# A change to a kernel

A Trainium2 kernel in raw Bass. Each change is traced through the code before it is run; then its result is given, and at the end why.

## The inputs

From the reference program:

~~~python
D_MODEL = 1024
BATCH = 1
SEQ = 512
DEPTH = 2
DIL_GROUPS = ((128, 1), (512, 4), (2048, 16))
N_GROUPS = 3
A_HEADS = 8
A_HEAD_DIM = 64
A_WIDTH = N_GROUPS * A_HEADS * A_HEAD_DIM
A_OUT = A_HEADS * A_HEAD_DIM
ROT_DIM = A_HEAD_DIM // 4
ROPE_THETA = 500000.0
ATT_BLOCK = 128
NEG_INF = -1e30
R_HEADS = 4
R_KEY_DIM = 128
R_VAL_DIM = 256
R_QK = R_HEADS * R_KEY_DIM
R_V = R_HEADS * R_VAL_DIM
R_CHUNK = 128
R_ROT_BASE = 10000.0
D_FF = 4 * D_MODEL
NORM_EPS = 1e-6
_SIZES = (A_WIDTH, A_WIDTH, A_WIDTH, R_QK, R_QK, R_V, R_V, D_MODEL, D_MODEL)
D_IN = sum(_SIZES)
SPLIT_POINTS = tuple(sum(_SIZES[:i + 1]) for i in range(len(_SIZES) - 1))
kernel_name = "dilated_attn_retention_gated_hybrid"
_drawn_inputs = setup_inputs
def setup_inputs(seed: int = 0) -> dict:
    key = jax.random.key(seed)
    ks = jax.random.split(key, 10)
    f32 = jnp.float32
    def w(k, shape, fan_in):
        return jax.random.normal(k, shape, f32) * (fan_in ** -0.5)
    def gain(k, shape):
        return 1.0 + 0.05 * jax.random.normal(k, shape, f32)
    return {
        "x": jax.random.normal(ks[0], (BATCH, SEQ, D_MODEL), f32),
        "mix_norm": gain(ks[1], (DEPTH, D_MODEL)),
        "w_in": w(ks[2], (DEPTH, D_MODEL, D_IN), D_MODEL),
        "w_a": w(ks[3], (DEPTH, A_OUT, D_MODEL), A_OUT),
        "w_b": w(ks[4], (DEPTH, R_V, D_MODEL), R_V),
        "w_o": w(ks[5], (DEPTH, D_MODEL, D_MODEL), D_MODEL),
        "ffn_norm": gain(ks[6], (DEPTH, D_MODEL)),
        "w_up": w(ks[7], (DEPTH, D_MODEL, D_FF), D_MODEL),
        "w_down": w(ks[8], (DEPTH, D_FF, D_MODEL), D_FF),
        "final_norm": gain(ks[9], (D_MODEL,)),
    }
def setup_inputs(seed=0):
    import zlib
    import numpy as np
    out = dict(_drawn_inputs(seed))
    spreads = {}
    factors = {}
    for name, (base, spread) in spreads.items():
        noise = np.random.default_rng([zlib.crc32(name.encode()), seed]).standard_normal(out[name].shape)
        drawn = base * np.exp(spread * noise) if base else spread * noise
        out[name] = __import__('jax').numpy.asarray(drawn.astype(out[name].dtype))
    for name, factor in factors.items():
        out[name] = (out[name] * factor).astype(out[name].dtype)
    return out
~~~

## The kernel

This version passes the check below. Parts that the changes do not touch are left out, as marked.

~~~python
from contextlib import ExitStack
import concourse.bass as bass
from concourse import mybir
P = 128
F32 = mybir.dt.float32
F32R = mybir.dt.float32r
BF16 = mybir.dt.bfloat16
ALU = mybir.AluOpType
ACT = mybir.ActivationFunctionType
EPS = 1e-6
HALVES = (slice(0, 1024), slice(1024, 2048))
SHUFFLE = [(i + 8 if i < 8 else i - 8) if i < 16 else i for i in range(32)]
# ... lines 13 to 16 left out
def trunk(nc, a):
    S = a["x"].shape[1]
    D = a["x"].shape[2]
    DEPTH = a["w_in"].shape[0]
    KT = D // P
    TB = S // P
# ... lines 23 to 87 left out
    with ExitStack() as ctx:
# ... lines 89 to 92 left out
        def sem(name):
            return ctx.enter_context(nc.semaphore(name))
        ident = sb("ident", [P, P], F32)
        ones = sb("ones", [P, P], F32)
# ... lines 97 to 102 left out
        rstd = sb("rstd", [P, 2 * TB], F32)
# ... lines 104 to 123 left out
        rstd_all = sb("rstd_all", [P, S], F32)
# ... lines 125 to 127 left out
        top = {}
        def at(scope, name, shape, dt):
            off = top.get(scope, zone0)
            n = 2 if dt == BF16 else 4
            for d in shape[1:]:
                n *= d
            top[scope] = off + -(-n // 32) * 32
            return nc.alloc_sbuf_tensor_at(name, shape, dt, offset=off)
# ... lines 136 to 139 left out
        top["square_hi"] = top["P"]
        top["qkR_hi"] = x_at + 6 * 4 * S
        top["qkR_lo"] = top["P"]
# ... lines 143 to 149 left out
        top["square_lo"] = top["P"]
# ... lines 151 to 161 left out
        rows = decay[0:2 * 2 * TB, 0:P]
        square_hi = at("square_hi", "square_hi", [P, S], F32R)
        square_lo = at("square_lo", "square_lo", [P, S], F32R)
        m_hi = at("G", "m_hi", [P, KT, S], F32R)
        m_lo = at("G", "m_lo", [P, KT, S], F32R)
        z_hi = at("G", "z_hi", [P, KT, S], F32R)
        z_lo = at("G", "z_lo", [P, KT, S], F32R)
        pad = top["G"]
        y_hi = at("G", "y_hi", [P, KA, S], F32R)
        y_lo = at("G", "y_lo", [P, KA, S], F32R)
        top["G"] += 4608
        sB = at("G", "sB", [P, 2, S], F32)
        sA1 = at("G", "sA1", [P, 2, S], F32)
        top["G"] += 512
        sA0 = at("G", "sA", [P, 2, S], F32)
        sA = [sA0, sA1, sA0, sA0]
        a_sets = [None] * SETS
        for r in (1, 2, 0):
            a_sets[r] = (at("M", f"a_hi{r}", [P, 4, 2 * P], F32R), at("M", f"a_lo{r}", [P, 4, 2 * P], F32R))
        acc = [at("M", "acc0", [P, TB, S], F32), tables]
        us = [at("M", f"u{i}", [P, KT, S], F32) for i in range(2)]
        spare = us[(CH - 2) % 2]
        spare_parts = [spare[:, 4 * i:4 * i + 4, :].rearrange("p k c -> p (k c)") for i in range(2)]
        spares = {6: spare_parts[0], 4: spare_parts[0], 7: spare_parts[1]}
        assert top["M"] == pad
        top["res_lo"], top["res_hi"] = zone0, zone0 + 3 * KT * S * 4
        res_hi = at("res_hi", "res_hi", [P, KT, S], F32R)
        res_lo = at("res_lo", "res_lo", [P, KT, S], F32R)
        top["N"] = pad
        ssum = at("N", "ssum", [P, S], F32)
        sq = at("N", "sq", [P, 2, S], F32)
        diag = at("N", "diag", [P, TB, P], F32)
        hn = at("N", "hn", [P, 2, S], F32)
        relu = at("N", "relu", [P, 2, S], F32)
        gh = [at("N", f"gh{i}", [P, 2048], F32) for i in range(2)]
        fdiag = at("N", "fdiag", [P, KT, P], F32)
        ssum_a = [sq[:].rearrange("p a (b c) -> p (a b) c", b=2), hn[:].rearrange("p a (b c) -> p (a b) c", b=2)]
        g_all = x[:, 0:2, :]
        top["T"] = pad + 8192
        vT_hi = at("T", "vT_hi", [P, 2, TB - 1, RV], F32R)
        vT_lo = at("T", "vT_lo", [P, 2, TB - 1, RV], F32R)
        vT_last = at("T", "vT_last", [P, 2, RV], F32)
        x_nat = at("X", "x_nat", [P, TB, D], F32)
        for k_, v_ in top.items():
            assert v_ <= nc.sbuf_usable_end, (k_, v_, nc.sbuf_usable_end)
        pj = [ps(f"pj{i}", S) for i in range(2)]
        sc = ps("sc", 2 * S)
        pt = ps("pt", 2 * S)
        yr = ps("yr", 2 * S)
        yo, rb = yr[:, 0:S], yr[:, S:2 * S]
        sigR = [qkR[:, 0, :], prob[:, 0, :]]
        sqR = [qkR[:, 1, :], prob[:, 1, :]]
        root = prob[:, 1, :]
        xbank = [sc[:, 0:S], sc[:, S:2 * S], pt[:, 0:S], pt[:, S:2 * S]]
        tbank = [yo, rb, pj[0][:], pj[1][:]]
        ybank = [yo, pj[0][:], pj[1][:], rb]
        zbank = [yo, rb, pt[:, 0:S], pt[:, S:2 * S]]
        wbank = [sc[:, 0:S], sc[:, S:2 * S], pj[0][:], pj[1][:]]
        def vbanks(l, g):
            return ((xbank, ybank), (zbank, wbank))[l > 0][g % 2]
        spread_bank = [rb if l == 0 else sc[:, 0:S] for l in range(DEPTH)]
        mean_bank = [(rb if l == 0 else pj[1])[:, 0:TB] for l in range(DEPTH)]
        def dbank(c, i):
            return pt if i in (5, 3) else (yr, sc)[(c + (i == 2)) % 2]
        turn_bank = [sc[:, 0:S], sc[:, S:2 * S], pj[0][:], pj[1][:],
                     pt[:, 0:S], pt[:, S:2 * S], pj[0][:], pj[1][:]]
        gains_in = sem("gains_in")
        mask_in = sem("mask_in")
        ident_in = sem("ident_in")
        tables_in = sem("tables_in")
        tables_done = sem("tables_done")
        const_set = sem("const_set")
        X_PIECES = ((0, 1), (1, 2), (2, 4), (4, 6), (6, 8))
        x_in = [sem(f"x_in{i}") for i in range(len(X_PIECES))]
        first_in = [sem(f"first_in{i}") for i in range(2)]
        half_in = sem("half_in")
        half_turned = sem("half_turned")
        half_copied = sem("half_copied")
        half_scaled = sem("half_scaled")
        half_split = sem("half_split")
        first_hi = sem("first_hi")
        first_lo = sem("first_lo")
        x_spilled = sem("x_spilled")
        x_back = sem("x_back")
        x_turned = sem("x_turned")
        x_init = sem("x_init")
        gain_set = sem("gain_set")
        pairs_open = sem("pairs_open")
        landed = [sem(f"landed{i}") for i in range(2)]
        hi_done = sem("hi_done")
        lo_done = sem("lo_done")
        mm_done = sem("mm_done")
        bank_free = [sem(f"bank_free{i}") for i in range(2)]
        sq_done = sem("sq_done")
        sum_done = sem("sum_done")
        mean_done = sem("mean_done")
        std_done = sem("std_done")
        rstd_done = sem("rstd_done")
        diag_done = sem("diag_done")
        spread_done = sem("spread_done")
        rstd_all_done = sem("rstd_all_done")
        rstd_sent = sem("rstd_sent")
        rstd_res = sem("rstd_res")
        total_done = sem("total_done")
        mean_sq = sem("mean_sq")
        hn_done = sem("hn_done")
        h_hi_done = sem("h_hi_done")
        h_ready = sem("h_ready")
        res_done = sem("res_done")
        v_done = sem("v_done")
        v_out = sem("v_out")
        rot_swap = sem("rot_swap")
        rot_sin = sem("rot_sin")
        rot_cos = sem("rot_cos")
        rot_out = sem("rot_out")
        att_qk = sem("att_qk")
        att_masked = sem("att_masked")
        att_exp = sem("att_exp")
        att_turned = sem("att_turned")
        att_probT = sem("att_probT")
        att_pv = sem("att_pv")
        u_out = sem("u_out")
        stats_sent = sem("stats_sent")
        other_in = sem("other_in")
        share_diff = sem("share_diff")
        share_exp = sem("share_exp")
        share_step = sem("share_step")
        share_done = sem("share_done")
        rows_turned = sem("rows_turned")
        rows_out = sem("rows_out")
        rows_sent = sem("rows_sent")
        share_in = sem("share_in")
        u_scaled = sem("u_scaled")
        y_done = sem("y_done")
        y_hi_done = sem("y_hi_done")
        y_ready = sem("y_ready")
        decay_in = sem("decay_in")
        st_mm = sem("st_mm")
        st_out = sem("st_out")
        key_hi = sem("key_hi")
# ... lines 302 to 372 left out
        rstd_scratch = nc.dram_tensor("rstd_scratch", [S, 1], F32, kind="Internal").ap()
# ... lines 374 to 380 left out
        def _(sp):
# ... lines 382 to 391 left out
                        sp.sem_inc(opens, 1)
                    sp.dma_start(dst, src).then_inc(landed[i], 16)
            def pair(v, *ts):
                d = raw[:].rearrange("p (o k c) -> p o k c", o=2, c=P)
                return [(d[:, o], v[:, :, t, :]) for o, t in enumerate(ts)]
            def cols(v, t):
                d = raw[:].rearrange("p (k c) -> p k c", k=KT)
                return [(d[:, m:m + 4, :], v[:, m:m + 4, t, :]) for m in (0, 4)]
            def half_unit(n, v, t):
                d = raw[:].rearrange("p (k c) -> p k c", k=KT)
                sp.wait_ge(lo_done, (n - 1) * 2 + 1 + UNIT_CREDIT)
                sp.dma_start(d[:, 0:KA, :], v[:, 0:KA, t, :]).then_inc(landed[0], 16)
                sp.wait_ge(lo_done, (n - 1) * 2 + 2 + UNIT_CREDIT)
                sp.sem_inc(landed[1], 16)
            for l in range(0, DEPTH):
                def value_weights(g):
                    t = COL_VR // (4 * P) + VR_AT.index(g) if g in VR_AT else 2 * GROUPS + V_GROUP[g]
                    for u in range(V_U):
                        d = raw[:].rearrange("p (k c) -> p k c", k=4)
                        n = l * LU + V0 + g * V_U + u
                        for i in range(2):
                            sp.wait_ge(lo_done, raw_before(n) * 2 + i + 1 + UNIT_CREDIT)
                            k = k_order(l)[4 * u + 2 * i]
                            if n == 0 and i == 0:
                                x_piece(1)
                                sp.dma_start(d[:, 1:2, :], w_in_v[l, :, 1:2, t, :]).then_inc(first_in[1], 16)
                                x_piece(2)
                                sp.sem_inc(landed[0], 16)
                                continue
                            sp.dma_start(d[:, 2 * i:2 * i + 2, :],
                                         w_in_v[l, :, k:k + 2, t, :]).then_inc(landed[i], 16)
                            if n == 0:
                                x_piece(3)
                                x_piece(4)
                def residues_of_rstd():
                    sp.wait_ge(rstd_done, l + 1)
                    sp.dma_start(rstd_scratch.rearrange("(b p) c -> p b c", p=P), rstd[:, 0:TB].unsqueeze(2),
                                 allow_slow_non_contiguous=True).then_inc(rstd_sent, 16)
                    sp.wait_ge(rstd_sent, l * 16 + 16)
                    sp.dma_start(rstd[:, TB:2 * TB], rstd_scratch.rearrange("(p r) c -> p (r c)", r=TB)).then_inc(rstd_res, 16)
                def x_out():
                    sp.wait_ge(h_ready, (2 * l + 1) * KT)
                    sp.dma_start(x_scratch, x[:]).then_inc(x_spilled, 16)
                def x_again():
                    sp.wait_ge(y_done, (l + 1) * PAIRS + 1)
                    sp.wait_ge(x_spilled, l * 16 + 16)
                    sp.dma_start(x[:], x_scratch).then_inc(x_back, 16)
                def vR_away(r):
                    sp.wait_ge(v_out, (l * VG + VR_AT[r] + 2) * TB)
                    h2 = slice(2 * r, 2 * r + 2)
                    sp.dma_start(vr_hi_scratch[:, h2], vT_hi[:].bitcast(F32).rearrange("p e b c -> p e (b c)")).then_inc(vr_sent, 16)
                    sp.dma_start(vr_lo_scratch[:, h2], vT_lo[:].bitcast(F32).rearrange("p e b c -> p e (b c)")).then_inc(vr_sent, 16)
                    sp.dma_start(vr_last_scratch[:, h2], vT_last[:]).then_inc(vr_sent, 16)
                def vR_back(i):
                    J = l * PAIRS + i
                    sp.wait_ge(vr_sent, (l + 1) * 96)
                    sp.wait_ge(rstd_all_done, 2 * l + 1)
                    sp.wait_ge(ret_mm, 2 * J + 2)
                    sp.dma_start(vR_hi[:].bitcast(F32).rearrange("p b c -> p (b c)"), vr_hi_scratch[:, i]).then_inc(vr_in, 16)
                    sp.dma_start(vR_lo[:].bitcast(F32).rearrange("p b c -> p (b c)"), vr_lo_scratch[:, i]).then_inc(vr_in, 16)
                    sp.dma_start(vR_last[:], vr_last_scratch[:, i]).then_inc(vr_in, 16)
                value_weights(0)
                value_weights(1)
                residues_of_rstd()
                value_weights(2)
                vR_away(0)
                value_weights(3)
                vR_away(1)
                value_weights(4)
                x_out()
                sp.wait_ge(rot_out, l * 8 * PAIRS + 1)
                sp.dma_start(tables[:], a["tables"]).then_inc(tables_in, 16)
                def first_four(n, v, i):
                    loads = [(n + g, v[l], PAIRS * g + i, PAIRS * (GROUPS + g) + i) for g in range(GROUPS)]
                    return loads + [(n + 3, v[l], COL_QR // P + i, COL_QR // P + RH + i)]
                def load_pair(n, v, t0, t1, opens=None):
                    load(n, pair(v, t0, t1), opens)
                def last_one(i):
                    load(l * LU + P0 + i * P_U + 4, cols(w_in_u[l], COL_GR // 256 + i))
                    sp.wait_ge(st_out, (l * PAIRS + i) * TB + 1)
                    sp.dma_start(decay[:], a["decay"][i]).then_inc(decay_in, 16)
                    vR_back(i)
                def exchange(J):
                    sp.wait_ge(att_exp, J * 16 + 16)
                    sp.dma_start(scratch.rearrange("(p r) c -> p r c", r=TB),
                                 stats[:, TB:2 * TB].rearrange("p b w h -> p b (w h)")).then_inc(stats_sent, 16)
                    sp.wait_ge(stats_sent, J * 16 + 16)
                    sp.dma_start(other[:].rearrange("p b w h -> p b (w h)"),
                                 scratch.rearrange("(b p) c -> p b c", p=P)).then_inc(other_in, 16)
                def spread_rows(J):
                    sp.wait_ge(rows_out, J + 1)
                    sp.dma_start(row_scratch.rearrange("r (b p) -> (r b) p", p=P), rows).then_inc(rows_sent, 16)
                    sp.wait_ge(rows_sent, J * 16 + 16)
                    by_head = row_scratch.rearrange("(w h) s -> h w s", h=2)
                    for hh in range(2):
                        src = by_head[hh].unsqueeze(0).to_broadcast([DH, 2, S])
                        sp.dma_start(spread_share[hh * DH:(hh + 1) * DH], src).then_inc(share_in, 16)
                for g, args in enumerate(first_four(l * LU + P0, w_in_t, 0)):
                    load_pair(*args, opens=pairs_open if g == 0 else None)
                for i in range(0, PAIRS - 1):
# ... lines 492 to 570 left out
        def _(act):
            nc.scalar.dma_start(ident[:], a["ident"]).then_inc(ident_in, 16)
            nc.scalar.dma_start(raw[:, 0:512].unsqueeze(1), w_in_v[0, :, 0:1, 2 * GROUPS, :]).then_inc(first_in[0], 16)
            nc.scalar.dma_start(gains[:], a["gains"]).then_inc(gains_in, 16)
            act.wait_ge(const_set, 4)
            nc.scalar.copy(warm[:], eps[:])
            def hi_halves(n, s):
                for i, c in enumerate(HALVES):
                    act.wait_ge(landed[i], raw_no(n) * 16 + 16)
                    nc.scalar.copy(w_hi[s][:, c], raw[:, c]).then_inc(hi_done, 1)
            def hi_sum(l, c, i, n):
                if c == CH - 1 and i in spares:
                    act.wait_ge(spare_added[i == 7], {6: 2 * l + 1, 4: 2 * l + 2, 7: l + 1}[i] * 16)
                    for h in HALVES:
                        nc.scalar.copy(w_hi[n % 2][:, h], spares[i][:, h]).then_inc(hi_done, 1)
# ... lines 586 to 592 left out
                for h in HALVES:
                    nc.scalar.copy(w_hi[n % 2][:, h], gh[slot][:, h]).then_inc(hi_done, 1)
# ... lines 595 to 602 left out
            def square(J, k):
                if k >= 2:
                    act.wait_ge(sum_done, J * (KT - 1) + max(k - 2, 1))
                nc.scalar.activation(sq[:, k % 2, :], x[:, k, :], ACT.Square).then_inc(sq_done, 1)
            def split(J, k):
                act.wait_ge(hn_done, J * KT + k + 1)
                nc.scalar.copy(h_hi[:, k, :], hn[:, k % 2, :]).then_inc(h_hi_done, 1)
            def by_residues(l, j):
                k = k_order(l)[j]
                act.wait_ge(h_ready, l * 2 * KT + j + 1)
                nc.scalar.copy(res_hi[:, k, :].rearrange("p (r m) -> p r m", r=4), by_residue(h_hi[:, k, :]))
                nc.scalar.copy(res_lo[:, k, :].rearrange("p (r m) -> p r m", r=4),
# ... lines 615 to 618 left out
            def x_copy(k):
                act.wait_ge(x_turned, k + 1)
                nc.scalar.copy(x[:, k, :], tbank[k % 4]).then_inc(x_init, 1)
# ... lines 622 to 624 left out
            def hi_half(n, i):
                act.wait_ge(landed[i], raw_no(n) * 16 + 16)
                nc.scalar.copy(w_hi[n % 2][:, HALVES[i]], raw[:, HALVES[i]]).then_inc(hi_done, 1)
            A, B = slice(0, 2 * P), slice(2 * P, 4 * P)
            act.wait_ge(half_turned, 1)
            nc.scalar.copy(x[:, 0, A], tbank[0][:, A]).then_inc(half_copied, 1)
            act.wait_ge(x_turned, 1)
            nc.scalar.copy(x[:, 0, B], tbank[2][:, B]).then_inc(x_init, 1)
            act.wait_ge(first_in[0], 16)
            nc.scalar.copy(w_hi[0][:, 0:512], raw[:, 0:512]).then_inc(first_hi, 1)
            act.wait_ge(half_scaled, 1)
            nc.scalar.copy(h_hi[:, 0, A], hn[:, 0, A]).then_inc(half_split, 1)
            act.wait_ge(hn_done, 1)
            nc.scalar.copy(h_hi[:, 0, B], hn[:, 0, B]).then_inc(h_hi_done, 1)
            act.wait_ge(first_in[1], 16)
            nc.scalar.copy(w_hi[0][:, 512:1024], raw[:, 512:1024]).then_inc(hi_done, 1)
# ... lines 641 to 656 left out
            for l in range(0, DEPTH):
# ... lines 658 to 662 left out
                def vR_high(r):
                    act.wait_ge(rstd_done, l + 1)
                    if r == 1:
                        act.wait_ge(vr_sent, (2 * l + 1) * 48)
                    for b in range(TB - 1):
                        act.wait_ge(v_done, (l * VG + VR_AT[r]) * (TB - 1) + b + 1)
                        nc.scalar.activation(vT_hi[:, :, b, :],
                                             vbanks(l, VR_AT[r])[b].rearrange("p (e c) -> p e c", e=2), ACT.Copy,
                                             scale=rstd[:, b:b + 1]).then_inc(vr_hi, 1)
# ... lines 672 to 683 left out
                def rot_in(i, u, o):
# ... lines 685 to 687 left out
                    if u < GROUPS:
                        nc.scalar.copy(rot[:], pj[o][:]).then_inc(bank_free[o], 1)
                    else:
                        nc.scalar.copy(rot[:], pj[o][:])
                        nc.scalar.copy(swp[0:64, :], pj[o][64:128, :])
                        nc.scalar.copy(swp[64:128, :], pj[o][0:64, :]).then_inc(bank_free[o], 1)
# ... lines 694 to 701 left out
                def probT_out(J, j):
# ... lines 703 to 708 left out
                    nc.scalar.copy(probTs[j][:, :, c],
# ... lines 710 to 713 left out
                def rows_copy(J):
                    act.wait_ge(rows_turned, J + 1)
                    nc.scalar.copy(rows, yo[0:2 * 2 * TB, 0:P]).then_inc(rows_out, 1)
                def key_high(J, o):
                    act.wait_ge(rot_out, J * 8 + 6 + o + 1 + 1)
                    act.wait_ge(x_spilled, l * 16 + 16)
                    nc.scalar.copy(qkR_hi[:, o, :], qkR[:, o, :]).then_inc(key_hi, 1)
                def st_high(J, j):
                    act.wait_ge(st_out, J * TB + ST_ORDER.index(j) + 1 + 1)
                    w = S - j * P
                    nc.scalar.copy(ST_hi[:, st0[j]:st0[j] + w], swp[:, 0:w]).then_inc(st_hi, 1)
                def ret_square(J, e):
                    act.wait_ge(ret_out, J * 2 + e + 1)
                    nc.scalar.activation(sqR[e], rb, ACT.Square).then_inc(ret_sq, 1)
# ... lines 728 to 730 left out
                def ret_hi(J):
                    act.wait_ge(ret_sum, J + 1)
                    nc.scalar.copy(square_hi[:], sqR[0]).then_inc(ret_sum_hi, 1)
                def ret_root(J):
                    act.wait_ge(ret_mean, J + 1)
                    nc.scalar.activation(root, rb, ACT.Sqrt, bias=eps[:], scale=1.0 / RV).then_inc(ret_std, 1)
# ... lines 737 to 791 left out
                def split_z(ks):
                    for k in ks:
                        nc.scalar.copy(z_hi[:, k, :], z[:, k, :]).then_inc(split_hi, 1)
                def y_split(j):
                    act.wait_ge(y_done, l * PAIRS + j + 1 + 1)
                    nc.scalar.copy(y_hi[:, j, :], y[:, j, :]).then_inc(y_hi_done, 1)
                gate("B", 0, 0)
                act.wait_ge(att_pv, last * 2 + 2)
                act.wait_ge(z_done, l * KT + KT - 2)
                split_z(range(0, 6))
                ret_root(last)
                rows_copy(last)
                ahead(l, G0, G_U, 0, 2)
                gate("B", 0, 1)
                gate("A", 1, 0)
                act.wait_ge(z_done, l * KT + KT)
                split_z(range(6, 8))
                gate("A", 1, 1)
                ahead(l, G0, G_U, 0, 3)
                for j in range(PAIRS):
                    y_split(j)
                for j in range(5, 16):
                    ahead(l, G0, G_U, 0, j - 1)
                    k, p = GATES[j - 1]
                    if k in "AB":
                        gate(k, p, 0)
                        gate(k, p, 1)
                ahead(l, G0, G_U, 3, 3)
                def added(u, o, count):
                    act.wait_ge(bank_free[o], count + BANK_CREDIT)
                for u in range(4):
                    ahead(l, O0, O_U, 0, u)
                    for o in range(2):
                        added(u, o, l * LQ + O0 - P0 + u + 1)
                        square(2 * l + 1, 2 * u + o)
                        split(2 * l + 1, 2 * u + o)
                def relu_out(c, u, o):
                    tile = (l * CH + c) * 8 + 2 * u + o
                    act.wait_ge(mm_done, m_unit(l, "U", c, u) * 2 + o + 1 + MM_CREDIT)
                    if tile >= 2:
                        act.wait_ge(u_done, tile - 1)
                    nc.scalar.activation(relu[:, o, :], pj[o][:], ACT.Relu).then_inc(bank_free[o], 1)
                def a_high(c, i):
                    p, w = d_no(c, i), us[c % 2]
                    if p >= SETS:
                        act.wait_ge(mm_done, m_unit(l, "D", *D_SEQ[p - SETS]) * 2 + 2 + MM_CREDIT)
                    if i in (1, 2, 4):
                        act.wait_ge(u_done, (l * CH + c) * 8 + (4 if i == 1 else 8))
                        src = w[:, 0:4, 0:2 * P] if i == 1 else w[:, 4:8, 0:2 * P] if i == 2 else w[:, 4:8, 2 * P:4 * P]
                    else:
                        act.wait_ge(a_sum, (l * CH + c) * 4 + {5: 1, 6: 2, 3: 3, 7: 4}[i])
                        src = ssum_a[i in (6, 7)]
                    nc.scalar.copy(a_sets[p % SETS][0][:], src).then_inc(a_hi_done, 1)
                def weights_high(j):
                    n = l * LU + M0 + j
                    act.wait_ge(mm_done, n * 2 - 2 + MM_CREDIT)
                    if j < len(M_SEQ):
                        kind, c, i = M_SEQ[j]
                        if kind == "D" and not plain(c, i):
                            hi_sum(l, c, i, n)
                            return
                    hi_halves(n, n % 2)
                def x_keep(i0):
                    for i in range(4):
                        act.wait_ge(x_natural, i0 + i + 1)
                        b, hf = (i0 + i) // 2, i % 2
                        nc.scalar.copy(acc[hf][:, b, :], xbank[i]).then_inc(x_kept, 1)
                def gains_keep():
                    for i in range(2):
                        act.wait_ge(g_spread, i + 1)
                        nc.scalar.copy(g_all[:, i, :], (yo, rb)[i]).then_inc(g_kept, 1)
# ... lines 863 to 880 left out
                def f_half(b):
                    act.wait_ge(f_rstd, b)
                    act.wait_ge(f_gain, 1)
                    nc.scalar.activation(acc[1][:, b, :], acc[1][:, b, :], ACT.Copy,
                                         scale=rstd[:, b:b + 1]).then_inc(f_last, 1)
# ... lines 886 to 918 left out
                if not last_layer:
                    def added_tile(j):
                        k = k_order(l + 1)[j]
                        act.wait_ge(hn_done, (2 * l + 2) * KT + j + 1)
                        nc.scalar.copy(h_hi[:, k, :], hn[:, j % 2, :]).then_inc(h_hi_done, 1)
                        if j >= 2:
                            act.wait_ge(sum_done, (2 * l + 2) * (KT - 1) + max(j - 2, 1))
# ... lines 926 to 935 left out
        def _(pool):
            nc.gpsimd.memset(ones[:], 1.0).then_inc(const_set, 1)
# ... lines 938 to 977 left out
        def _(dve):
# ... lines 979 to 988 left out
            def lo_half(n, s, i, src=raw):
                s, c = n % 2, HALVES[i]
                dve.wait_ge(hi_done, n * 2 + i + 1)
                nc.vector.tensor_tensor(w_lo[s][:, c], src[:, c], w_hi[s][:, c], ALU.subtract).then_inc(lo_done, 1)
# ... lines 993 to 1001 left out
            def add_square(J, k):
                dve.wait_ge(sq_done, J * KT + k + 1)
                if k > 1:
                    dve.wait_ge(sum_done, J * (KT - 1) + k - 1)
                nc.vector.tensor_tensor(ssum[:], sq[:, 0, :] if k == 1 else ssum[:], sq[:, k % 2, :],
                                        ALU.add).then_inc(sum_done, 1)
            def split(J, j, k=None):
                k = j if k is None else k
                dve.wait_ge(h_hi_done, J * KT + j + 1)
                nc.vector.tensor_tensor(h_lo[:, k, :], hn[:, j % 2, :], h_hi[:, k, :],
                                        ALU.subtract).then_inc(h_ready, 1)
# ... lines 1013 to 1017 left out
            def rms(i):
                dve.wait_ge(std_done, i + 1)
                nc.vector.reciprocal(rstd[:, 0:TB], std[:]).then_inc(rstd_done, 1)
                dve.wait_ge(rstd_done, i + 1)
            def rms_diag(l):
                for b in range(TB):
                    mm = nc.vector.tensor_scalar(diag[:, b, :], ident[:], rstd[:, b:b + 1], None, ALU.mult)
                mm.then_inc(diag_done, 1)
            def rms_spread(l):
                dve.wait_ge(spread_done, l + 1)
                nc.vector.tensor_copy(rstd_all[:], spread_bank[l]).then_inc(rstd_all_done, 1)
                dve.wait_ge(rstd_all_done, 2 * l + 1)
            def rms_squared(l):
                dve.wait_ge(total_done, l + 1)
                nc.vector.tensor_scalar(rstd_all[:], rb, 1.0 / D, EPS, ALU.mult, ALU.add).then_inc(mean_sq, 1)
                dve.wait_ge(mean_sq, l + 1)
                nc.vector.reciprocal(rstd_all[:], rstd_all[:]).then_inc(rstd_all_done, 1)
                dve.wait_ge(rstd_all_done, 2 * l + 2)
# ... lines 1036 to 1045 left out
            nc.vector.tensor_tensor(w_lo[0][:, 0:512], raw[:, 0:512], w_hi[0][:, 0:512],
                                    ALU.subtract).then_inc(first_lo, 1)
            split(0, 0)
            dve.wait_ge(hi_done, 1)
            nc.vector.tensor_tensor(w_lo[0][:, 512:1024], raw[:, 512:1024], w_hi[0][:, 512:1024],
                                    ALU.subtract).then_inc(lo_done, 1)
# ... lines 1052 to 1069 left out
            for l in range(0, DEPTH):
# ... lines 1071 to 1076 left out
                for g in range(VG):
                    if g > 0:
                        lo(l * LU + V0 + g * V_U + 2, 0)
                    for b in range(TB):
# ... lines 1081 to 1084 left out
                        if g not in VR_AT:
# ... lines 1086 to 1089 left out
                            nc.vector.tensor_scalar(vA[:, b, w * AW:(w + 1) * AW], vbanks(l, g)[b],
                                                    rstd[:, at_:at_ + 1], None, ALU.mult).then_inc(v_out, 1)
# ... lines 1092 to 1096 left out
                        if b < TB - 1:
                            dve.wait_ge(vr_hi, (2 * l + r) * (TB - 1) + b + 1)
                            nc.vector.scalar_tensor_tensor(
                                out=vT_lo[:, :, b, :], in0=by_head, scalar=rstd[:, b:b + 1], in1=vT_hi[:, :, b, :],
                                op0=ALU.mult, op1=ALU.subtract).then_inc(v_out, 1)
                        else:
                            nc.vector.tensor_scalar(vT_last[:], by_head, rstd[:, b:b + 1], None,
# ... lines 1104 to 1108 left out
                for i in range(4):
                    mm = nc.vector.tensor_tensor(tables[:, i, :], tables[:, i, :], rstd_all[:], ALU.mult)
# ... lines 1111 to 1158 left out
                def shares_begin(J):
# ... lines 1160 to 1163 left out
                    nc.vector.tensor_tensor(share[:, :, 0, :], least[:], own[:, :, 0, :], ALU.subtract).then_inc(share_diff, 1)
                    nc.vector.tensor_tensor(share[:, :, 1, :], least[:], res[:, :, 0, :], ALU.subtract).then_inc(share_diff, 1)
                def shares_end(J):
# ... lines 1167 to 1175 left out
                    nc.vector.tensor_tensor(share, share, least[:].unsqueeze(2).to_broadcast([P, TB, 2, 2]),
# ... lines 1177 to 1188 left out
                def st_decayed(J, j):
# ... lines 1190 to 1194 left out
                    nc.vector.tensor_tensor(dst, rb[:, ST_BANK[j]:ST_BANK[j] + w], decay[:, 0:w], ALU.mult).then_inc(st_out, 1)
                def key_low(J, o):
                    dve.wait_ge(key_hi, J * 2 + o + 1)
                    nc.vector.tensor_tensor(qkR_lo[:, o, :], qkR[:, o, :], qkR_hi[:, o, :],
                                            ALU.subtract).then_inc(key_lo, 1)
                def st_low(J, j):
                    w = S - j * P
                    dve.wait_ge(st_hi, J * (TB - 1) + j + 1)
                    nc.vector.tensor_tensor(ST_lo[:, st0[j]:st0[j] + w], swp[:, 0:w], ST_hi[:, st0[j]:st0[j] + w],
                                            ALU.subtract).then_inc(st_lo, 1)
# ... lines 1205 to 1207 left out
                def ret_copy(i, e):
                    dve.wait_ge(ret_mm, (l * PAIRS + i) * 2 + e + 1 + 2)
                    nc.vector.tensor_scalar(z_of(i, e), rb, 1.0, None, ALU.mult).then_inc(ret_out, 1)
                def gate_scale(i, o):
                    dve.wait_ge(mm_done, (l * LU + P0 + i * P_U + 4) * 2 + o + 1 + MM_CREDIT)
                    nc.vector.tensor_tensor(silu[:, o, :], pj[o][:], rstd_all[:], ALU.mult).then_inc(bank_free[o], 1)
# ... lines 1214 to 1219 left out
                def ret_lo(J):
                    dve.wait_ge(ret_sum_hi, J + 1)
                    nc.vector.tensor_tensor(square_lo[:], sqR[0], square_hi[:], ALU.subtract).then_inc(ret_sum_lo, 1)
# ... lines 1223 to 1289 left out
                def gate(k, p, o):
# ... lines 1291 to 1295 left out
                    nc.vector.tensor_tensor(dst[:, o, :], pj[o][:], rstd_all[:], ALU.mult).then_inc(bank_free[o], 1)
                attend(PAIRS - 1, (lambda: gate("A", 0, 0), lambda: gate("A", 0, 1)))
                def split_z(ks):
                    for k in ks:
                        dve.wait_ge(split_hi, l * KT + k + 1)
                        nc.vector.tensor_tensor(z_lo[:, k, :], z[:, k, :], z_hi[:, k, :],
                                                ALU.subtract).then_inc(split_done, 1)
                def y_split(j):
                    dve.wait_ge(y_hi_done, l * PAIRS + j + 1)
                    nc.vector.tensor_tensor(y_lo[:, j, :], y[:, j, :], y_hi[:, j, :],
                                            ALU.subtract).then_inc(y_ready, 1)
                def merge(p):
# ... lines 1308 to 1324 left out
                    for o in range(2):
# ... lines 1326 to 1330 left out
                        nc.vector.tensor_tensor(ml, sA[p][:, o, :], mh, ALU.subtract).then_inc(m_ready, 1)
# ... lines 1332 to 1341 left out
                split_z(range(6, 8))
                gate("A", 1, 1)
                y_sum(PAIRS - 1)
                lo(g0 + 4, 0)
                y_split(0)
                dve.wait_ge(gate_sigmoid, l * 16 + 4)
                dve.wait_ge(mm_done, (g0 + 3) * 2 + 1 + MM_CREDIT)
                nc.vector.tensor_tensor(sB[:, 0, :], pj[0][:], sB[:, 0, :], ALU.mult).then_inc(bank_free[0], 1)
                for j in range(1, PAIRS):
                    y_split(j)
                merge(0)
                lo(g0 + 6, 0)
                gate("B", 1, 0)
                gate("B", 1, 1)
                lo(g0 + 7, 1)
                for p in range(1, 3):
                    merge(p)
                    for u, k in ((1, "A"), (2, "B")):
                        lo(g0 + (p + 1) * G_U + u, u % 2)
                        gate(k, p + 1, 0)
                        gate(k, p + 1, 1)
                    lo(g0 + (p + 1) * G_U + 3, 1)
                merge(3)
                def x_add(n, t, o):
                    dve.wait_ge(mm_done, n * 2 + o + 1 + MM_CREDIT)
                    nc.vector.tensor_tensor(x[:, t, :], pj[o][:], x[:, t, :], ALU.add).then_inc(bank_free[o], 1)
                dve.wait_ge(gain_set, l + 1)
                dve.wait_ge(x_back, l * 16 + 16)
                for u in range(4):
                    lo(l * LU + O0 + u + 1, (u + 1) % 2)
                    for o in range(2):
                        x_add(l * LU + O0 + u, 2 * u + o, o)
                        dve.wait_ge(bank_free[o], l * LQ + O0 - P0 + u + 1 + BANK_CREDIT)
                        scale_and_split(2 * l + 1, 2 * u + o, gain[:, 0, :])
                def relu_square(c, u, o):
                    tile = (l * CH + c) * 8 + 2 * u + o
                    to = us[c % 2][:, 2 * u + o, :]
                    dve.wait_ge(bank_free[o], l * LQ + M0 - P0 + 4 * c + u + 1 + BANK_CREDIT)
                    nc.vector.tensor_tensor(to, relu[:, o, :], rstd_all[:], ALU.mult).then_inc(relu_scaled, 1)
                    dve.wait_ge(relu_scaled, tile + 1)
                    nc.vector.tensor_tensor(to, to, relu[:, o, :], ALU.mult).then_inc(u_done, 1)
                def weights_low(j):
                    n = l * LU + M0 + j
                    if j < len(M_SEQ):
                        kind, c, i = M_SEQ[j]
                        if kind == "D" and not plain(c, i):
                            for hf in range(2):
                                lo_half(n, n % 2, hf, spares[i] if c == CH - 1 and i in spares else
                                        gh[slot_of(l, c, i in (1, 5, 6, 4))])
                            return
                    lo(n, n % 2)
                def a_parts(c):
                    w = us[c % 2]
                    return w[:, 0:4, 0:2 * P], w[:, 4:8, 0:2 * P], w[:, 0:4, 2 * P:4 * P], w[:, 4:8, 2 * P:4 * P]
                def sum_of(c, i):
                    a11, a12, a21, a22 = a_parts(c)
                    base = (l * CH + c) * 4
                    held = {5: (c - 1, 3), 6: (c - 1, 7), 3: (c, 5), 7: (c, 6)}[i]
                    if held[0] >= 0:
                        dve.wait_ge(a_ready, l * LD + d_no(*held) + 1)
                    if i == 5:
                        dve.wait_ge(u_done, (l * CH + c) * 8 + 8)
                        nc.vector.tensor_tensor(ssum_a[0], a21, a22, ALU.subtract).then_inc(a_sum, 1)
                    elif i == 6:
                        dve.wait_ge(a_sum, base + 1)
                        nc.vector.tensor_tensor(ssum_a[1], ssum_a[0], a11, ALU.subtract).then_inc(a_sum, 1)
                    elif i == 3:
                        dve.wait_ge(a_sum, base + 2)
                        nc.vector.tensor_tensor(ssum_a[0], ssum_a[1], a12, ALU.add).then_inc(a_sum, 1)
                    else:
                        nc.vector.tensor_tensor(ssum_a[1], a11, a21, ALU.subtract).then_inc(a_sum, 1)
                def a_low(c, i):
# ... lines 1414 to 1418 left out
                    nc.vector.tensor_tensor(to_lo[:], src, to_hi[:], ALU.subtract).then_inc(a_ready, 1)
                def evict(c, i):
# ... lines 1421 to 1431 left out
                    else:
                        nc.vector.tensor_tensor(to, to, out, ALU.subtract if i in (6, 7) else ALU.add).then_inc(acc_done, 2)
                def evict_half(i, b):
# ... lines 1435 to 1440 left out
                    nc.vector.tensor_tensor(to, to, out, ALU.subtract if i in (6, 7) else ALU.add).then_inc(acc_done, 1)
# ... lines 1442 to 1448 left out
                def f_inverse(b0, b1, count):
                    dve.wait_ge(f_std, count)
                    nc.vector.reciprocal(rstd[:, b0:b1], std[:, b0:b1]).then_inc(f_rstd, 1)
                    dve.wait_ge(f_rstd, count)
                def f_scaled(b, hf):
                    nc.vector.scalar_tensor_tensor(out=acc[hf][:, b, :], in0=acc[hf][:, b, :], scalar=rstd[:, b:b + 1],
# ... lines 1455 to 1537 left out
            f_scaled(3, 0)
        @block.tensor
        def _(pe):
            pe.sem_inc(mm_done, MM_CREDIT)
            pe.sem_inc(ret_mm, 2)
            pe.wait_ge(const_set, 1)
            def warm_up(n):
                for _ in range(n):
                    nc.tensor.matmul(rb[:, 0:P], ones[:], ones[:], start=True, stop=True)
            warm_up(WARM // 2)
            pe.wait_ge(ident_in, 16)
            pe.wait_ge(const_set, 4)
            def x_turn(k, blocks=range(TB)):
                for i, (k0, k1) in enumerate(X_PIECES):
                    if k == k0 and i > 0:
                        pe.wait_ge(x_in[i], 16)
                if k >= 4:
                    pe.wait_ge(x_init, k - 3)
                bank = tbank[k % 4] if blocks[0] == 0 else tbank[2]
                for b in blocks:
                    last = nc.tensor.transpose(bank[:, b * P:(b + 1) * P], x_nat[:, b, k * P:(k + 1) * P],
                                               ident[:])
                last.then_inc(x_turned if blocks[-1] == TB - 1 else half_turned, 1)
            pe.wait_ge(half_in, 16)
            x_turn(0, range(0, 2))
            pe.wait_ge(x_in[0], 16)
            x_turn(0, range(2, 4))
            warm_up(3)
            def mean(J):
                pe.wait_ge(sum_done, (J + 1) * (KT - 1))
                for b in range(TB):
                    mm = nc.tensor.matmul(mean_bank[J // 2][:, b:b + 1], ssum[:, b * P:(b + 1) * P], inv_d[:],
                                          start=True, stop=True)
                mm.then_inc(mean_done, 1)
            def total(l):
                pe.wait_ge(sum_done, (2 * l + 2) * (KT - 1))
                nc.tensor.matmul(rb, ones[:], ssum[:], start=True, stop=True).then_inc(total_done, 1)
            def spread(l):
                pe.wait_ge(diag_done, l + 1)
                for b in range(TB):
                    mm = nc.tensor.matmul(spread_bank[l][:, b * P:(b + 1) * P], ones[:], diag[:, b, :], start=True, stop=True)
                mm.then_inc(spread_done, 1)
            def weights(n, half=1):
                pe.wait_ge(lo_done, n * 2 + half + 1 + UNIT_CREDIT)
            def three(out, s, wc, acts, first, last):
                nc.tensor.matmul(out, w_hi[s][:, wc], acts[0], start=first, stop=False)
                nc.tensor.matmul(out, w_hi[s][:, wc], acts[1], start=False, stop=False)
                return nc.tensor.matmul(out, w_lo[s][:, wc], acts[0], start=False, stop=last)
            def tile_half(s, o, acts, ks, kt=KT, ready=None, by_tile=False):
                for k in ks:
                    if ready:
                        ready(k)
                    at_ = o * 1024 + k * P if by_tile else k * 256 + o * P
                    mm = three(pj[o][:], s, slice(at_, at_ + P),
                               (acts[0][:, k, :], acts[1][:, k, :]), k == 0, k == kt - 1)
                if ks[-1] == kt - 1:
                    mm.then_inc(mm_done, 1)
            def unit(n, q, s, acts, kt=KT, ready=None, behind=None):
                def first(k):
                    if k % (KT // 2) == 0:
                        weights(n, k // (KT // 2))
                    if ready:
                        ready(k)
                for o in range(2):
                    pe.wait_ge(bank_free[o], q + BANK_CREDIT)
                    if o == 1 and kt < KT:
                        weights(n)
                    for ks in (range(0, 4), range(4, 8))[:kt // 4]:
                        tile_half(s, o, acts, ks, kt, first if o == 0 else None)
                        if behind:
                            behind(o, ks[0] // 4)
            h = (h_hi, h_lo)
# ... lines 1610 to 1617 left out
            for l in range(DEPTH):
# ... lines 1619 to 1749 left out
                def st(i, j):
                    J = l * PAIRS + i
                    if j == 0:
                        pe.wait_ge(key_lo, J * 2 + 2)
                        pe.wait_ge(ret_std, J + 1)
                        pe.wait_ge(rstd_all_done, 2 * l + 1)
# ... lines 1756 to 1759 left out
                    out, k, q = rb[:, at_:at_ + S - q0], slice(j * P, (j + 1) * P), slice(q0, S)
# ... lines 1761 to 1763 left out
                def ret(i, e):
# ... lines 1765 to 1771 left out
                    for j in range(TB):
                        out, v, t = rb[:, j * P:S], slice(e * P, (e + 1) * P), slice(st0[j], st0[j] + S - j * P)
# ... lines 1774 to 1780 left out
                def ret_ones(J):
                    pe.wait_ge(ret_sum_lo, J + 1)
                    pe.wait_ge(ret_out, J * 2 + 2)
                    nc.tensor.matmul(rb, ones[:].bitcast(F32R), square_hi[:], start=True, stop=False)
                    nc.tensor.matmul(rb, ones[:].bitcast(F32R), square_lo[:], start=False, stop=True).then_inc(ret_mean, 1)
# ... lines 1786 to 1900 left out
                def gains_spread():
                    pe.wait_ge(fdiag_done, 1)
                    for i in range(2):
                        for k in range(4):
                            mm = nc.tensor.matmul((yo, rb)[i][:, k * P:(k + 1) * P], ones[:], fdiag[:, 4 * i + k, :],
# ... lines 1906 to 1921 left out
def constants(S, D):
# ... lines 1923 to 1929 left out
    cosA, sinA = np.ones((P, S), f), np.zeros((P, S), f)
# ... lines 1931 to 1968 left out
~~~

## The check

Each version is built for the chip and then run in the instruction-level simulator with its race detector on. The run must end, and the outputs must be finite and agree with the reference within bounds. A version can fail by a data race, a semaphore race, a deadlock, NaN or inf, wrong values, a read of memory that it has not written, or a refusal by the build. The simulator fills memory that was never written with NaN and refuses most reads of bytes that still belong to an earlier tile. The race detector takes semaphore waits and drains, with what follows from them, as order. Queue order serves between TensorE's matmuls and transposes, except in the row-tile case below; on another engine it does not order a compute instruction's write after an earlier compute instruction's read, whatever the distance. It also counts as data races, when nothing orders them, two engines on one PSUM bank and 32-partition quadrant, reads included; two matmuls from different row tiles of one tiling mode into one bank and quadrant; and two Pool instructions in which different Q7 cores both read or both write the same 16 partitions, the cores being counted from each operand's start partition. A wait on an engine's compute instruction covers its earlier compute instructions. Most reads of SBUF or PSUM bytes last written under another tensor's name are refused, padding included.

## Change 1, to the kernel above

~~~diff
--- before.py
+++ after.py
@@ -424,9 +424,8 @@
                                 x_piece(3)
                                 x_piece(4)
                 def residues_of_rstd():
-                    sp.wait_ge(rstd_done, l + 1)
-                    sp.dma_start(rstd_scratch.rearrange("(b p) c -> p b c", p=P), rstd[:, 0:TB].unsqueeze(2),
-                                 allow_slow_non_contiguous=True).then_inc(rstd_sent, 16)
+                    sp.wait_ge(rstd_all_done, 2 * l + 1)
+                    sp.dma_start(rstd_scratch.rearrange("t c -> c t"), rstd_all[0:1, :]).then_inc(rstd_sent, 16)
                     sp.wait_ge(rstd_sent, l * 16 + 16)
                     sp.dma_start(rstd[:, TB:2 * TB], rstd_scratch.rearrange("(p r) c -> p (r c)", r=TB)).then_inc(rstd_res, 16)
                 def x_out():
@@ -452,8 +451,8 @@
                     sp.dma_start(vR_last[:], vr_last_scratch[:, i]).then_inc(vr_in, 16)
                 value_weights(0)
                 value_weights(1)
+                value_weights(2)
                 residues_of_rstd()
-                value_weights(2)
                 vR_away(0)
                 value_weights(3)
                 vR_away(1)
~~~

### Trace

1. Hunks in order. Hunk 1: `residues_of_rstd` waits for `rstd_all_done >= 2*l + 1` instead of `rstd_done >= l + 1`, and fills `rstd_scratch` from `rstd_all[0:1, :]` instead of `rstd[:, 0:TB]`. `rstd_sent` still gains 16, and the load into `rstd[:, TB:2*TB]` is unchanged. Hunk 2: on the SP queue the call moves from before `value_weights(2)` to after it, ahead of `vR_away(0)`.

2. Are the values the same? `spread` multiplies `ones` by `diag[:, b, :]`, and `diag` is `ident` scaled by `rstd[:, b:b+1]`. Column b*128+c of `rstd_all` is therefore rstd[c, b] on every partition, row 0 included. The old store put rstd[p, b] at scratch row b*128+p. Token 0, token 300 (b=2, p=44) and token 511 (b=3, p=127) land at the same rows as before. Values agree.

3. Is the new operand legal? `rstd_scratch` is [512, 1]; "t c -> c t" gives [1, 512], matching `rstd_all[0:1, :]`, F32 on both sides. The SBUF side steps partitions only in dim 0, as the Trainium skill's DMA page requires, and the last dim is contiguous on both sides. The awkward 4-byte runs are gone.

4. Are the bytes written before the read? `rms_spread` increments `rstd_all_done` on the copy into `rstd_all`; `rms_squared` makes the second increment of a layer. Layer 0 has counts 1 and 2, layer 1 has 3 and 4, so thresholds 1 and 3 name the spread copy. The removed `rstd_done` wait is covered, since `diag` is made from `rstd` before `spread`. Data order holds; when that copy takes place is the remaining question.

5. Where is the spread in the schedule? The call of `rms_spread` is in left-out lines, so its place must come from its users. For l=0 `spread_bank` is `rb`, and `vbanks(0, g)` gives `ybank`, with `rb` last, to odd groups. PE's `st` also writes `rb` and waits directly for `rstd_all_done >= 2*l + 1`. If the spread preceded group 1, the evictions of `rb` in groups 1 and 3 would be its later users before `st`. The direct wait fits a spread that uses `rb` after group 3.

6. The other layer and the memory plan fit the same place. For l=1 group 4 is even and holds `zbank`, which includes `rb`; the spread uses `sc[:, 0:S]`, which is `wbank[0]`, free once group 3 is evicted. `diag` ends at pad + 2048 + 4096 + 2048 = pad + 8192, exactly where zone "T" with `vT_hi` starts, so `diag` can stay live while the retention values are made. The first printed DVE consumer of `rstd_all` is the `tables` scaling after the `for g in range(VG)` loop. The spread therefore most likely sits near the end of that loop or just behind it, in the left-out lines before the scaling.

7. What does SP withhold meanwhile? Each group has two four-k units on the single `raw` buffer. Group 2 loads units 4 and 5; unit 5 needs the low halves of unit 4, which DVE makes by `lo(l * LU + V0 + g * V_U + 2, 0)` at g=1. SP can get through those, then stops at `rstd_all_done >= 1`. `value_weights(3)`, units 6 and 7, stands behind that wait, as does `value_weights(4)`.

8. DVE at g=2 begins with `lo` of unit 6, whose `lo_half` waits for `hi_done`. ACT's `hi_half` waits for `landed`, and `landed` for unit 6 comes only from `value_weights(3)`. With the spread behind group 2, DVE never reaches `rms_spread`: SP waits for DVE, DVE for ACT, ACT for SP. A residue group's eviction would wait on `rstd_res` from the same stopped queue as well.

9. Could an early spread save it? If `rms_spread` ran before `lo` of unit 6, SP would pass. The call is unseen, so this remains possible. The delayed call must also still supply `rstd_res` before its first reader; that wait is left out.

10. Weighing: values, shapes and the DMA are sound, and no unordered access appears. The new wait ties the weight stream to a copy that bank reuse and the `st` wait place late in the value phase, and that phase needs the weights. Forecast: a circular wait in layer 0, with some chance of a pass if the spread is early.

Verdict before the run: it deadlocks (chance of passing: 27 in 100).

### Result

The version deadlocked.

~~~text
DeadlockException: Deadlock detected!
simulate(): machine quiescent with 9 timeline(s) still parked — deadlock:
  Core 0: DVE waits for ACT, ACT waits for SP, SP waits for DVE.
  Core 0: DVE is stuck at I-3860 (TensorTensor, kernel.py:991): hi_done (Sem128) is 12 and must be >= 13. ACT I-1042 (TensorCopy, kernel.py:579) would add 1, but ACT is stuck at it; 363 more instructions would add to it.
  Core 0: ACT is stuck at I-1042 (TensorCopy, kernel.py:579): landed0 (Sem126) is 96 and must be >= 112. SP I-145 (DMACopy, kernel.py:421) would add 16, but comes 5 instructions after I-137, where SP is stuck; 135 more instructions would add to it.
  Core 0: SP is stuck at I-137 (DMACopy, kernel.py:428): rstd_all_done (Sem140) is 0 and must be >= 1. DVE I-3909 (TensorCopy, kernel.py:1027) would add 1, but comes 26 instructions after I-3860, where DVE is stuck; 3 more instructions would add to it.
  Core 0: PL is stuck at I-3387 (EventSemaphore, just before kernel.py:949): bank_free0 (Sem131) is 1 and must be >= 2. ACT I-1080 (TensorCopy, kernel.py:688) would add 1, but comes 22 instructions after I-1042, where ACT is stuck; 111 more instructions would add to it.
  Core 0: PE is stuck at I-7602 (EventSemaphore, just before kernel.py:1677): lo_done (Sem129) is 16 and must be >= 17. DVE I-3860 (TensorTensor, kernel.py:991) would add 1, but D
~~~

## Why change 1 failed

Another version passed the same check. Against the failing version (the hunks that bear on the fault; 5 others are left out):

~~~diff
--- before.py
+++ after.py
@@ -424,8 +429,9 @@
                                 x_piece(3)
                                 x_piece(4)
                 def residues_of_rstd():
-                    sp.wait_ge(rstd_all_done, 2 * l + 1)
-                    sp.dma_start(rstd_scratch.rearrange("t c -> c t"), rstd_all[0:1, :]).then_inc(rstd_sent, 16)
+                    sp.wait_ge(rstd_done, l + 1)
+                    sp.dma_start(rstd_scratch.rearrange("(b p) c -> p b c", p=P), rstd[:, 0:TB].unsqueeze(2),
+                                 allow_slow_non_contiguous=True).then_inc(rstd_sent, 16)
                     sp.wait_ge(rstd_sent, l * 16 + 16)
                     sp.dma_start(rstd[:, TB:2 * TB], rstd_scratch.rearrange("(p r) c -> p (r c)", r=TB)).then_inc(rstd_res, 16)
                 def x_out():
@@ -451,8 +457,8 @@
                     sp.dma_start(vR_last[:], vr_last_scratch[:, i]).then_inc(vr_in, 16)
                 value_weights(0)
                 value_weights(1)
+                residues_of_rstd()
                 value_weights(2)
-                residues_of_rstd()
                 vR_away(0)
                 value_weights(3)
                 vR_away(1)
~~~

SP stops in `residues_of_rstd` at `sp.wait_ge(rstd_all_done, 2 * l + 1)`, where the message shows `rstd_all_done` at 0 with 1 needed. The only instruction that would supply it in time is the `tensor_copy` of `rms_spread` on DVE (I-3909), 26 instructions behind I-3860, where DVE is stuck. I-3860 is the subtract of `lo_half`, waiting for `hi_done >= 13`, that is n*2+i+1 with n=6, i=0. The ACT copy that would add it waits for `landed0` at 112 and sees 96. The missing 16 come from SP I-145, the `dma_start` inside `value_weights`, which stands after I-137 in the same queue. At two units per group, unit 6 opens `value_weights(3)`.

So SP waits for DVE, DVE for ACT, ACT for SP. The rule comes from the code and the message: a queue cannot issue a load behind a wait whose fulfilment needs that load.

The two hunks shown of the repair restore `sp.wait_ge(rstd_done, l + 1)` and the earlier call. That cures the cycle. A chip would hang too: the waits are real semaphore waits, and the Trainium skill's page on debugging hangs names an unsatisfiable set of semaphore waits as a cause.

The trace in hindsight. The forecast was right. Step 8 decided it: DVE held at the low half of unit 6, ACT at `landed`, SP at the new wait, exactly the reported ring. Steps 5 and 6 placed `rms_spread` by inference, since its call is left out; the message puts its copy 26 instructions after I-3860, which settles the doubt of step 9 against an early spread. Whether the spread follows group 3 or group 4, as those steps suggested, the message does not pin. Step 4's "The removed `rstd_done` wait is covered" is true for order, and step 8 shows its timing cost. Step 8 has one wrong name: by its line in the message (579), the copy at which ACT is stuck is the one in `hi_halves`, not the one in `hi_half`; both wait for `landed` in the same way, so the ring is unchanged.

To carry over. When a DMA queue's wait is swapped for a later semaphore, check whether the instruction that raises it stands, on its engine, behind work fed by loads that the same queue issues after the wait.
